# A change to a kernel

A Trainium2 kernel in raw Bass. Each change is traced through the code before it is run; then its result is given, and at the end why.

## The inputs

From the reference program:

~~~python
D_MODEL = 1024
BATCH = 1
SEQ = 1024
DEPTH = 2
GRID_W = 64
D_ATTN = D_MODEL // 2
D_HGRN = D_MODEL // 4
D_CONV = D_MODEL - D_ATTN - D_HGRN
HEAD_DIM = 64
N_HEADS = D_ATTN // HEAD_DIM
N_KV_HEADS = 2
KV_GROUP = N_HEADS // N_KV_HEADS
ROPE_THETA = 10000.0
Q_BLOCK = 128
HGRN_HEAD_DIM = 64
HGRN_HEADS = D_HGRN // HGRN_HEAD_DIM
HGRN_CHUNK = 64
F_MIN = 1e-6
CONV_WIDTH = 31
CONV_PAD = (CONV_WIDTH - 1) // 2
D_FF = ((8 * D_MODEL // 3 + 255) // 256) * 256
EPS = 1e-6
LN_EPS = 1e-5
SPLITS = (D_ATTN, N_KV_HEADS * HEAD_DIM, N_KV_HEADS * HEAD_DIM,
          D_HGRN, D_HGRN, D_HGRN, D_HGRN, D_HGRN, D_CONV, D_CONV)
D_IN_PROJ = int(sum(SPLITS))
SPLIT_IDX = tuple(int(c) for c in np.cumsum(SPLITS)[:-1])
kernel_name = "hybrid_attn_hgrn2_conformer_encoder"
_drawn_inputs = setup_inputs
def setup_inputs(seed: int = 0) -> dict:
    key = jax.random.key(seed)
    ks = jax.random.split(key, 24)
    f32 = jnp.float32
    def gain(k, shape):
        return 1.0 + 0.02 * jax.random.normal(k, shape, f32)
    def bias(k, shape):
        return 0.02 * jax.random.normal(k, shape, f32)
    def dense(k, shape, fan_in):
        return jax.random.normal(k, shape, f32) * fan_in ** -0.5
    return {
        "x": jax.random.normal(ks[0], (BATCH, SEQ, D_MODEL), f32),
        "mix_norm_w": gain(ks[1], (DEPTH, D_MODEL)),
        "w_in": dense(ks[2], (DEPTH, D_MODEL, D_IN_PROJ), D_MODEL),
        "q_norm_w": gain(ks[3], (DEPTH, HEAD_DIM)),
        "k_norm_w": gain(ks[4], (DEPTH, HEAD_DIM)),
        "hgrn_lb_logits": 0.5 * jax.random.normal(ks[5], (DEPTH, 2, D_HGRN), f32),
        "hgrn_gnorm_w": gain(ks[6], (DEPTH, HGRN_HEAD_DIM)),
        "conv_dw_w": dense(ks[7], (DEPTH, CONV_WIDTH, D_CONV), CONV_WIDTH),
        "conv_dw_b": bias(ks[8], (DEPTH, D_CONV)),
        "conv_ln_w": gain(ks[9], (DEPTH, D_CONV)),
        "conv_ln_b": bias(ks[10], (DEPTH, D_CONV)),
        "conv_pw_w": dense(ks[11], (DEPTH, D_CONV, D_CONV), D_CONV),
        "conv_pw_b": bias(ks[12], (DEPTH, D_CONV)),
        "attn_out_norm_w": gain(ks[13], (DEPTH, D_ATTN)),
        "conv_out_norm_w": gain(ks[14], (DEPTH, D_CONV)),
        "w_out": dense(ks[15], (DEPTH, D_MODEL, D_MODEL), D_MODEL),
        "ffn_norm_w": gain(ks[16], (DEPTH, D_MODEL)),
        "w_gate": dense(ks[17], (DEPTH, D_MODEL, D_FF), D_MODEL),
        "w_up": dense(ks[18], (DEPTH, D_MODEL, D_FF), D_MODEL),
        "w_down": dense(ks[19], (DEPTH, D_FF, D_MODEL), D_FF),
    }
def setup_inputs(seed=0):
    import zlib
    import numpy as np
    out = dict(_drawn_inputs(seed))
    spreads = {}
    factors = {'q_norm_w': 4.278,
     'k_norm_w': 4.7,
     'hgrn_gnorm_w': 8.0,
     'conv_ln_w': 4.287,
     'conv_ln_b': 4.122,
     'attn_out_norm_w': 3.235,
     'conv_out_norm_w': 5.447,
     'ffn_norm_w': 3.748,
     'conv_pw_b': 4.9}
    for name, (base, spread) in spreads.items():
        noise = np.random.default_rng([zlib.crc32(name.encode()), seed]).standard_normal(out[name].shape)
        drawn = base * np.exp(spread * noise) if base else spread * noise
        out[name] = __import__('jax').numpy.asarray(drawn.astype(out[name].dtype))
    for name, factor in factors.items():
        out[name] = (out[name] * factor).astype(out[name].dtype)
    return out
~~~

## The kernel

This version passes the check below. Parts that the changes do not touch are left out, as marked.

~~~python
from contextlib import ExitStack
import numpy as np
import concourse.bass as bass
from concourse import mybir
ALU = mybir.AluOpType
ACT = mybir.ActivationFunctionType
AX = mybir.AxisListType
F32 = mybir.dt.float32
F32R = mybir.dt.float32r
U8 = mybir.dt.uint8
U32 = mybir.dt.uint32
BF16 = mybir.dt.bfloat16
P = 128
DEPTH = 2
S = 1024
D = 1024
KT = D // P
HALF = 512
HD = 64
D_ATTN, D_HGRN, D_CONV = 512, 256, 256
N_KV = 2
GRID_W = 64
ROPE_THETA = 10000.0
CONV_WIDTH = 31
PAD = CONV_WIDTH // 2
D_FF = 2816
FT = D_FF // P
# ... lines 28 to 35 stand in the diff
            6, 7, 12, 13,
            14, 15)
GROUPS = (8, 8, 6)
N_IN, N_OUT = len(IN_ORDER), D // P
JOBS = N_IN + N_OUT + sum(2 * g + N_OUT for g in GROUPS)
JOB_OUT = N_IN
JOB_FFN = JOB_OUT + N_OUT
# ... lines 43 to 51 left out
def build(nc, x_in, w8, w6, vecs, lb_in, pw_in, consts, cos_sin_in, masks_in, y):
    with ExitStack() as ctx:
        base = [16512]
        def at(name, offset, shape, dt=F32):
            return nc.alloc_sbuf_tensor_at(name, shape, dt, offset=offset)
        def sb(name, shape, dt=F32, size=4):
            off = base[0]
            n = size
            for d in shape[1:]:
                n *= d
            base[0] += (n + 31) // 32 * 32
            return at(name, off, shape, dt)
        def sem(name):
            return ctx.enter_context(nc.semaphore(name))
        X0 = base[0]
        X = sb("x_res", [P, KT, S])
        H0 = base[0]
        HH = sb("h_hi", [P, KT, S], F32R)
        HL = sb("h_lo", [P, KT, S], F32R)
        WR = sb("w_raw", [P, 2, KT, P])
        WH = sb("w_hi", [P, 2, KT, P], F32R)
        WL = sb("w_lo", [P, 2, KT, P], F32R)
        cst = sb("consts", [P, NCONST])
        vec_all = sb("vec_all", [P, DEPTH, NVEC])
# ... lines 76 to 82 stand in the diff
        lb = sb("lb", [P, 8])
        small = sb("small", [P, 16])
        negmax = sb("negmax", [P, 64])
# ... lines 86 to 92 stand in the diff
        AL = at("act_lo", A0 + 32768, [P, 8, S], F32R)
        T0 = at("tmp0", A0 + 65792, [P, S])
        T1 = at("tmp1", A0 + 65792 + 4096, [P, S])
        cos_sin = at("cos_sin", A0 + 65792, [P, 2, S])
        cos, sin = cos_sin[:, 0, :], cos_sin[:, 1, :]
# ... lines 98 to 104 stand in the diff
        SN = at("gate_k", A0 + 8448 + 16384, [P, 4, S])
        QV = at("hgrn_qv", A0 + 8448 + 32768, [P, 4, S])
        G = at("hgrn_g", A0 + 8448 + 49152, [P, 2, S])
        QKV = at("qkv", X0, [P, 6, S])
        CA = at("conv_acc", X0 + 24576, [P, 2, S])
        RQ = at("rope_rs", A0 + 8448, [P, S])
# ... lines 111 to 130 stand in the diff
        KLL = at("k_lo", off, [P, N_KV, S], F32R); off += 8192
        QS = at("q_stack", off, [P, 2, HALF], F32R); off += 4096
        assert off <= H0 + 65536 - 8192
        off = A0 + 8448
        VST = at("v_stack", off, [P, KT, N_KV, 2, HD], F32R); off += 8192
        PTH = at("pt_hi", off, [P, 2, HALF], F32R); off += 4096
        PTL = at("pt_lo", off, [P, 2, HALF], F32R); off += 4096
        OT = at("o_tmp", off, [HD, HALF]); off += 2048
# ... lines 139 to 142 left out
        B01 = ctx.enter_context(nc.psum_tensor("b01", [P, 2, HALF], F32))
        B23 = ctx.enter_context(nc.psum_tensor("b23", [P, 2, HALF], F32))
        B45 = ctx.enter_context(nc.psum_tensor("b45", [P, 2, HALF], F32))
        B67 = ctx.enter_context(nc.psum_tensor("b67", [P, 2, HALF], F32))
        JP = (B01, B23)
        def flat(t):
            return t[:, :, :].rearrange("p a b -> p (a b)")
# ... lines 150 to 170 left out
        s_rsq = sem("rope_square")
        s_rst = sem("rope_stat")
        s_rrt = sem("rope_root")
        s_rn = sem("rope_normed")
        s_rr = sem("rope_rotated")
        s_rd = sem("rope_done")
        s_dw = sem("dw_step")
# ... lines 178 to 197 stand in the diff
        s_kq = sem("k_split_hi")
        s_kl2 = sem("k_split_lo")
        s_kd = sem("k_dup")
        s_vt = sem("v_transposed")
        s_vh = sem("v_hi")
        s_vl = sem("v_lo")
        s_qh = sem("q_hi")
        s_ql2 = sem("q_lo")
        s_as = sem("attn_scores")
        s_mx = sem("attn_max")
        s_ex = sem("attn_exp")
        s_ri = sem("attn_rinv")
        s_pn = sem("attn_p_pool")
        s_pm = sem("attn_p_dve")
        s_pt = sem("attn_pt")
        s_pth = sem("attn_pt_hi")
        s_ptl = sem("attn_pt_lo")
        s_pv = sem("attn_pv")
        s_ot = sem("attn_o_lo")
        s_oo = sem("attn_o_done")
        def wait_alone(eng, s, value):
# ... lines 219 to 231 stand in the diff
            sp.dma_start(X[:, :, :], x_in).then_inc(s_x, 16)
            for dst, src in ((cst[:], consts), (vec_all[:], vecs), (lbl[:], lb_in), (pw_all[:], pw_in),
                             (mask_f32[:], masks_in)):
                sp.dma_start(dst, src).then_inc(s_const, 16)
            for s in counters:
                sp.sem_inc(s, 1)
# ... lines 238 to 240 left out
            def stream(l, jobs, first_job, first_block, src):
                kt = src.shape[2] // P
                view = src.rearrange("j p (k c) -> j p k c", k=kt)
                with sp.Fori(0, jobs // 2) as j:
                    for slot in range(2):
                        blk = first_block + 2 * j + slot
# ... lines 247 to 261 left out
        def _(pool):
            pool.memset(small[:, 8:9], 0.0).then_inc(s_split, 1)
            pool.memset(small[:, 9:10], 0.0).then_inc(s_split, 1)
            def split(slot, job):
                ge(pool, s_whi, job + 1)
                pool.tensor_tensor(WL[:, slot, :, :], WR[:, slot, :, :], WH[:, slot, :, :].bitcast(F32),
                                   ALU.subtract).then_inc(s_split, 1)
            split(0, 0)
            def splits(l, first_job, jobs):
                with pool.Fori(0, jobs // 2) as j:
                    split(1, l * JOBS + first_job + 2 * j + 1)
                    split(0, l * JOBS + first_job + 2 * j + 2)
            with pool.Fori(0, DEPTH) as l:
# ... lines 275 to 293 stand in the diff
                    pool.tensor_scalar(PB[:, u % 2, 0, :], PB[:, u % 2, 0, :], rinv[:, n:n + 1], None,
                                       ALU.mult).then_inc(s_pn, 1)
                splits(l, JOB_OUT, N_OUT)
                first = JOB_FFN
                pairs = 0
                for gi, g in enumerate(GROUPS):
                    with pool.Fori(0, g) as j:
# ... lines 301 to 304 left out
                        pool.tensor_tensor(AL[:, bass.ds(j, 1), :].rearrange("p o s -> p (o s)"), T1[:, :],
                                           AH[:, bass.ds(j, 1), :].rearrange("p o s -> p (o s)").bitcast(F32),
                                           ALU.subtract).then_inc(s_al, 1)
# ... lines 308 to 311 left out
        def _(act):
            def round_hi(slot, job, count, done):
                act.wait_ge(s_raw[slot], count)
                ge(act, s_job, done)
                act.copy(WH[:, slot, :, :], WR[:, slot, :, :]).then_inc(s_whi, 1)
            round_hi(0, 0, 16, 0)
            def next_hi(par, pair, job):
                ge(act, s_job, job)
                if par == 0:
                    act.wait_ge(s_raw[1], (pair + 1) * 16)
                    act.copy(WH[:, 1, :, :], WR[:, 1, :, :]).then_inc(s_whi, 1)
                else:
                    act.wait_ge(s_raw[0], (pair + 2) * 16)
                    act.copy(WH[:, 0, :, :], WR[:, 0, :, :]).then_inc(s_whi, 1)
# ... lines 326 to 332 left out
            def norm_hi(l, n):
                ge(act, s_stat, l * 2 + n + 1)
                act.activation(RS[:, :], flat(B45), ACT.Sqrt, bias=small[:, 1:2], scale=1.0 / D).then_inc(s_root, 1)
# ... lines 336 to 357 left out
            act.activation(lbl[:, :, :], lbl[:, :, :], ACT.Exp).then_inc(s_lbe, 1)
            with act.Fori(0, DEPTH) as l:
                norm_hi(l, 0)
                act.dma_start(cos_sin[:, :, :], cos_sin_in).then_inc(s_rope, 16)
                def to_qkv(j, par, ps):
                    act.copy(QKV[:, bass.ds(2 * j + par, 1), :].rearrange("p o s -> p (o s)"), ps).then_inc(s_free[par], 1)
# ... lines 364 to 370 left out
                for t in range(5):
                    ge(act, s_rst, l * 5 + t)
                    act.activation(RQ2[:, :], QKV[:, t, :], ACT.Square).then_inc(s_rsq, 1)
                    ge(act, s_rst, l * 5 + t + 1)
                    ge(act, s_rn, l * 5 + t)
                    act.activation(RQ[:, :], flat(B45), ACT.Sqrt, bias=small[:, 2:3] if t < 4 else small[:, 1:2],
                                   scale=1.0 if t < 4 else 1.0 / HD).then_inc(s_rrt, 1)
                def gates(j, par, ps):
                    i = bass.ds(2 * j + par, 1)
                    act.activation(SF[:, i, :].rearrange("p o s -> p (o s)"), ps, ACT.Sigmoid)
                    act.activation(SN[:, i, :].rearrange("p o s -> p (o s)"), ps, ACT.Sigmoid,
                                   scale=-1.0).then_inc(s_free[par], 1)
                ge(act, s_rd, l * 5 + 5)
                job_pairs(l, 10, 4, gates, gates)
                def to_qv(j, par, ps):
                    act.copy(QV[:, bass.ds(2 * j + par, 1), :].rearrange("p o s -> p (o s)"), ps).then_inc(s_free[par], 1)
                job_pairs(l, 14, 4, to_qv, to_qv)
                def to_g(j, par, ps):
                    act.activation(G[:, par, :], ps, ACT.Silu).then_inc(s_free[par], 1)
                job_pairs(l, 18, 2, to_g, to_g)
# ... lines 391 to 420 stand in the diff
                    act.activation(NR[:, t, :], flat(ps), ACT.Sqrt, bias=small[:, 1:2],
                                   scale=1.0 / HD).then_inc(s_ta, 1)
                ge(act, s_tv, tv + 2)
                act.activation(SQT[:, 0:2, :], CA[:, :, :], ACT.Square).then_inc(s_ta, 1)
                ge(act, s_tp, tp + 4)
                act.activation(NR[:, 0, :], flat(B23), ACT.Sqrt, bias=small[:, 3:4],
                               scale=1.0 / D_CONV).then_inc(s_ta, 1)
# ... lines 428 to 431 left out
                ins.then_inc(s_ta, 1)
# ... lines 433 to 437 left out
                ins.then_inc(s_ta, 1)
                ge(act, s_tp, tp + 6)
                act.activation(NR[:, 0, :], flat(B01), ACT.Sqrt, bias=small[:, 1:2],
                               scale=1.0 / D_CONV).then_inc(s_ta, 1)
                act.drain()
                for g in range(N_KV):
                    act.copy(KHH[64 * g:64 * g + 64, g, :], QKV[64 * g:64 * g + 64, 4, :]).then_inc(s_kq, 1)
                act.drain()
                for g in range(N_KV):
                    o = 64 - 64 * g
                    act.copy(KHH[o:o + 64, g, :], KHH[64 * g:64 * g + 64, g, :].bitcast(F32)).then_inc(s_kd, 1)
                ge(act, s_kl2, l * 2 + 2)
                for g in range(N_KV):
                    o = 64 - 64 * g
                    act.copy(KLL[o:o + 64, g, :], KLL[64 * g:64 * g + 64, g, :].bitcast(F32)).then_inc(s_kd, 1)
                ge(act, s_vt, l + 1)
                act.copy(VST[:, :, :, 0, :], B67[:, :, :].rearrange("p a (b g e) -> p (a b) g e", g=N_KV, e=HD)).then_inc(s_vh, 1)
                def q_hi(u):
# ... lines 456 to 459 left out
                    act.copy(QS[r, u % 2, :], QKV[r, t, h * HALF:(h + 1) * HALF]).then_inc(s_qh, 1)
# ... lines 461 to 492 left out
                for n, (k, src) in enumerate(MIX):
                    if n == 4:
                        ge(act, s_tp, tp + 7)
                        act.activation(NR[:, 0, :], flat(B45), ACT.Sqrt, bias=small[:, 1:2],
                                       scale=1.0 / D_ATTN).then_inc(s_ta, 1)
# ... lines 498 to 501 left out
                    act.copy(HH[:, k, :], src).then_inc(s_mh, 1)
# ... lines 503 to 505 left out
                first, pairs = JOB_FFN, 0
                for gi, g in enumerate(GROUPS):
                    with act.Fori(0, g) as j:
# ... lines 509 to 513 left out
                        act.activation(T0[:, :], flat(B01), ACT.Silu).then_inc(s_free[0], 1)
# ... lines 515 to 517 left out
                        act.copy(AH[:, bass.ds(j, 1), :].rearrange("p o s -> p (o s)"), T1[:, :]).then_inc(s_ah, 1)
# ... lines 519 to 528 left out
        def _(dve):
            SUB, MUL, ADD = ALU.subtract, ALU.mult, ALU.add
            def mul(out, a, b):
                return dve.tensor_tensor(out, a, b, MUL)
            dve.memset(small[:, 1:2], EPS)
            dve.memset(small[:, 2:3], EPS * HD)
# ... lines 535 to 542 stand in the diff
                dve.drain()
                ge(dve, s_sq, i + 1)
                dve.tensor_tensor(ACC[:, :], ACC[:, :], SQ[:, :], ADD).then_inc(s_acc, 1)
            dve.wait_ge(s_x, 16)
            for k in range(KT):
                add_square(k)
# ... lines 549 to 558 left out
            dve.tensor_copy(small[:, 8:9], ll[:, 0, 0:1]).then_inc(s_small, 1)
# ... lines 560 to 605 left out
            with dve.Fori(0, DEPTH) as l:
# ... lines 607 to 618 left out
                def glu(j, par, ps):
                    ge(dve, s_free[0], l * (JOBS // 2) + 3 + j + 1)
                    u = U[:, bass.ds(j, 1), PAD:PAD + S].rearrange("p o s -> p (o s)")
                    dve.tensor_tensor(u, ps, u, MUL).then_inc(s_free[1], 1)
                job_pairs(l, 6, 4, None, glu)
                dve.wait_ge(s_rope, (l + 1) * 16)
                for t in range(5):
# ... lines 626 to 629 left out
                    dve.scalar_tensor_tensor(src, src, col("qn" if t < 4 else "kn"), RQ[:, :], MUL, MUL).then_inc(s_rn, 1)
# ... lines 631 to 634 left out
                    dve.tensor_tensor(src, src, RT[:, :], ADD).then_inc(s_rd, 1)
                dve.drain()
                for w in range(CONV_WIDTH):
                    for t in range(2):
# ... lines 639 to 645 left out
                        ins.then_inc(s_dw, 1)
                dve.drain()
                for par in range(2):
                    ge(dve, s_free[par], l * (JOBS // 2) + 7)
                for dt in range(4):
                    dve.tensor_scalar(SF[:, dt, :], SF[:, dt, :], lb[:, 4 + dt:5 + dt], lb[:, dt:dt + 1], MUL, ADD)
                    dve.tensor_scalar(SN[:, dt, :], SN[:, dt, :], lb[:, 4 + dt:5 + dt], None, MUL)
# ... lines 653 to 660 stand in the diff
                for dt in range(4):
                    run = SF[:, dt, :] if dt < 2 else SF[:, dt, ::-1]
# ... lines 663 to 729 stand in the diff
                dve.reciprocal(NR[:, :, :], NR[:, :, :])
                dve.drain()
                dve.scalar_tensor_tensor(HO[:, :, :], HO[:, :, :], col("hgn"), NR[:, :, :], MUL, MUL)
                dve.drain()
                mul(HO[:, :, :], HO[:, :, :], G[:, :, :]).then_inc(s_tv, 1)
                ge(dve, s_tp, tp + 3)
                for t in range(2):
                    ins = dve.scalar_tensor_tensor(CA[:, t, :], flat(B01), -1.0 / D_CONV, CA[:, t, :], MUL, ADD)
                ins.then_inc(s_tv, 1)
# ... lines 739 to 743 left out
                ins.then_inc(s_tv, 1)
# ... lines 745 to 749 left out
                ins.then_inc(s_tv, 1)
                dve.drain()
                ge(dve, s_kq, l * 2 + 2)
                for g in range(N_KV):
                    r = slice(64 * g, 64 * g + 64)
                    dve.tensor_tensor(KLL[r, g, :], QKV[r, 4, :], KHH[r, g, :].bitcast(F32), SUB).then_inc(s_kl2, 1)
                ge(dve, s_vh, l + 1)
                dve.tensor_tensor(VST[:, :, :, 1, :], B67[:, :, :].rearrange("p a (b g e) -> p (a b) g e", g=N_KV, e=HD),
                                  VST[:, :, :, 0, :].bitcast(F32), SUB).then_inc(s_vl, 1)
                def q_lo(u):
# ... lines 760 to 762 left out
                    dve.tensor_tensor(QS[o, u % 2, :], QKV[r, t, h * HALF:(h + 1) * HALF],
                                      QS[r, u % 2, :].bitcast(F32), SUB).then_inc(s_ql2, 1)
                def o_sum(u):
                    t, par, h = u // 4, (u // 2) % 2, u % 2
                    ge(dve, s_ot, l * 16 + u + 1)
                    dve.tensor_tensor(QKV[64 * par:64 * par + 64, t, h * HALF:(h + 1) * HALF],
                                      B67[0:64, u % 2, :], OT[:, :], ADD).then_inc(s_oo, 1)
# ... lines 770 to 824 left out
                first, pairs = JOB_FFN, 0
# ... lines 826 to 843 left out
        def _(pe):
# ... lines 845 to 849 left out
            def jobs(l, first, count, xh, xl, order, s_k, k0, each=None):
                with pe.Fori(0, count // 2) as j:
                    for par in range(2):
# ... lines 853 to 855 left out
                        last = len(order) - 1
# ... lines 857 to 869 left out
            with pe.Fori(0, DEPTH) as l:
# ... lines 871 to 874 left out
                for t in range(6):
                    if t < 5:
# ... lines 877 to 879 left out
                        full(B45, head_ones, RQ2[:, :]).then_inc(s_rst, 1)
                    if t > 0:
                        ge(pe, s_rn, l * 5 + t)
                        ge(pe, s_rd, l * 5 + t - 1)
                        full(B67, rot, QKV[:, t - 1, :]).then_inc(s_rr, 1)
                jobs(l, 10, 4, HH, HL, order, s_hl, l * 16)
                jobs(l, 14, 4, HH, HL, order, s_hl, l * 16)
# ... lines 887 to 930 stand in the diff
                full(B67, head_ones, SQT[:, 1, :]).then_inc(s_tp, 1)
                ge(pe, s_dw, (l + 1) * 2 * CONV_WIDTH)
                full(B01, ones, CA[:, 0, :], True, False)
                full(B01, ones, CA[:, 1, :], False, True).then_inc(s_tp, 1)
                ge(pe, s_ta, ta + 4)
                full(B23, ones, SQT[:, 0, :], True, False)
                full(B23, ones, SQT[:, 1, :], False, True).then_inc(s_tp, 1)
# ... lines 938 to 941 left out
                ins.then_inc(s_tp, 1)
                ge(pe, s_ta, ta + 7)
                full(B01, ones, SQT[:, 0, :], True, False)
                full(B01, ones, SQT[:, 1, :], False, True).then_inc(s_tp, 1)
# ... lines 946 to 948 left out
                ins.then_inc(s_vt, 1)
                ge(pe, s_ta, ta + 8)
                ge(pe, s_kd, (l + 1) * 4)
                def pv(v, kt):
# ... lines 953 to 963 left out
                    ins.then_inc(s_pv, 1)
                for u in range(18):
                    v = u - 1
                    for m in range(4):
# ... lines 968 to 978 left out
                        if 0 <= v < 16:
                            for kt in (2 * m, 2 * m + 1):
# ... lines 981 to 989 left out
                                ins.then_inc(s_pt, 1)
# ... lines 991 to 999 left out
                ins.then_inc(s_tp, 1)
# ... lines 1001 to 1003 left out
                first, pairs = JOB_FFN, 0
# ... lines 1005 to 1010 left out
def _tables():
# ... lines 1012 to 1015 left out
    half = HD // 2
# ... lines 1017 to 1024 left out
                a = h * 64 + q * 32 + i
                rot[a + 16, a] = -1.0
                rot[a, a + 16] = 1.0
    ones = np.ones((P, P), f)
    heads = np.zeros((P, P), f)
    heads[:64, :64] = heads[64:, 64:] = 1.0
# ... lines 1031 to 1043 stand in the diff
    from concourse.bass_utils import run_bass_kernel_spmd
    a = {k: np.asarray(v) for k, v in inputs.items()}
    def blocks(w, cols=None, rows=KT):
        n = w.shape[1] // P
        b = w.reshape(rows, P, n, P).transpose(2, 1, 0, 3).reshape(n, P, rows * P)
        return b if cols is None else b[list(cols)]
# ... lines 1050 to 1069 left out
    consts, cos_sin, masks = _tables()
# ... lines 1071 to 1087 left out
~~~

## The check

Each version is built for the chip and then run in the instruction-level simulator with its race detector on. The run must end, and the outputs must be finite and agree with the reference within bounds. A version can fail by a data race, a semaphore race, a deadlock, NaN or inf, wrong values, a read of memory that it has not written, or a refusal by the build. The simulator fills memory that was never written with NaN and refuses most reads of bytes that still belong to an earlier tile.

## Change 1, to the kernel above

~~~diff
--- before.py
+++ after.py
@@ -28,8 +28,10 @@
 EPS, LN_EPS, F_MIN = 1e-6, 1e-5, 1e-6
 C = 128
 NC = S // C
-LEVELS = 6
-BLOCKS = (128, 64, 32, 16, 8)
+STEPS = 2 * NC
+LEAF = 8
+BLOCKS = (128, 64, 32, 16)
+Q_START, Q_LEAF, RECT, K_LEAF, K_END, V_SLOT, SLOTS = 0, 1, 2, 6, 7, 8, 9
 IN_ORDER = (0, 1, 2, 3, 4, 5,
             18, 16, 19, 17,
             8, 9, 10, 11,
@@ -76,7 +78,7 @@
         vec = sb("vec", [P, NVEC])
         pw_all = sb("pw_all", [P, DEPTH, 2 * D_CONV])
         pw = sb("pw", [P, 2, D_CONV])
-        masks = sb("masks", [P, 2, LEVELS, C], U8, 1)
+        masks = sb("masks", [P, 2, 3, C], U8, 1)
         keep = sb("keep", [P, S], BF16, 2)
         lbl = sb("lb_logits", [P, DEPTH, 4])
         lb_all = sb("lb_all", [P, DEPTH, 8])
@@ -86,7 +88,7 @@
         rowsum = sb("rowsum", [P, 64])
         rinv = sb("rinv", [P, 64])
         state = sb("state", [P, 4, P])
-        dec = sb("dec", [P, 2, 2])
+        dec = sb("dec", [P, 4, 2])
         rot, ones, head_ones, ident = (cst[:, i * P:(i + 1) * P] for i in range(4))
         A0 = base[0]
         AH = at("act_hi", A0, [P, 8, S], F32R)
@@ -98,7 +100,7 @@
         SQ, ACC = T0, T1
         RS = at("rs", A0, [P, S])
         HT = at("h_tmp", A0 + 4096, [P, 3, S])
-        mask_f32 = at("mask_f32", A0, [P, 2, LEVELS, C])
+        mask_f32 = at("mask_f32", A0, [P, 2, 3, C])
         UW = 1056
         U = at("conv_u", A0, [P, 2, UW])
         SF = at("gate_b", A0 + 8448, [P, 4, S])
@@ -111,20 +113,13 @@
         RT = at("rope_t", A0 + 8448 + 4096, [P, S])
         RQ2 = at("rope_sq", A0 + 8448 + 8192, [P, S])
         off = H0
-        EX, QL, KL, KIN, QB, TOK, MS = [], [], [], [], [], [], []
-        for d in range(2):
-            EX.append(at(f"ex{d}", off, [P, 2, 7, C])); off += 7168
-            QL.append(at(f"ql{d}", off, [P, 2, LEVELS, C])); off += 6144
-            KL.append(at(f"kl{d}", off, [P, 2, LEVELS, C])); off += 6144
-            KIN.append(at(f"kin{d}", off, [P, 4, C])); off += 2048
-            QB.append(at(f"qb{d}", off, [P, 2, C])); off += 1024
-            TOK.append(at(f"tok{d}", off, [P, 4, C])); off += 2048
-            MS.append(at(f"ms{d}", off, [P, 4, C])); off += 2048
-        E2 = []
-        for d in range(2):
-            E2.append(at(f"e2{d}", off, [P, 2, 2, C])); off += 2048
-        HO = at("hgrn_o", off, [P, 2, S]); off += 8192
-        assert off <= H0 + 65536
+        EX, TOK, MS = [], [], []
+        for b in range(4):
+            EX.append(at(f"ex{b}", off, [P, SLOTS, 2, C])); off += SLOTS * 1024
+            TOK.append(at(f"tok{b}", off, [P, 2, 2, C])); off += 2048
+            MS.append(at(f"ms{b}", off, [P, 2, 2, C])); off += 2048
+        off = H0 + 65536 - 8192
+        HO = at("hgrn_o", off, [P, 2, S])
         off = H0
         PB = at("probs", off, [P, 2, 4, S]); off += 32768
         KHH = at("k_hi", off, [P, N_KV, S], F32R); off += 8192
@@ -178,20 +173,21 @@
         s_gf = sem("gate_f")
         s_gl = sem("gate_log")
         s_gb = sem("gate_sum")
-        s_d = [sem("diff_fw"), sem("diff_bw")]
-        s_e = [sem("exp_fw"), sem("exp_bw")]
-        s_ql = [sem("ql_fw"), sem("ql_bw")]
-        s_kl = [sem("kl_fw"), sem("kl_bw")]
-        s_tr = [sem("tr_fw"), sem("tr_bw")]
-        s_tok = [sem("tok_fw"), sem("tok_bw")]
+        s_hd = sem("hgrn_diff")
+        s_pd = sem("hgrn_diff_pool")
+        s_he = sem("hgrn_exp")
+        s_qm = sem("hgrn_q_mul")
+        s_km = sem("hgrn_k_mul")
+        s_tr = sem("hgrn_transposed")
+        s_tok = sem("hgrn_tok")
         s_sc = sem("hgrn_scores")
-        s_cp = sem("hgrn_scores_taken")
-        s_ho = [sem("ho_fw"), sem("ho_bw")]
-        s_hof = [sem("ho_taken_fw"), sem("ho_taken_bw")]
+        s_rc = sem("hgrn_halves_copied")
+        s_cp = sem("hgrn_masked_copied")
+        s_ho = sem("hgrn_out")
+        s_st = sem("hgrn_state")
         s_ta = sem("tail_act")
         s_tv = sem("tail_dve")
         s_tp = sem("tail_pe")
-        s_kv = [sem("kv_fw"), sem("kv_bw")]
         s_mf = sem("mix_attn_f32")
         s_mh = sem("mix_hi")
         s_ml = sem("mix_lo")
@@ -219,13 +215,24 @@
             eng.wait_ge(s, value)
             eng.sem_inc(s_passed, 1)
         counters = [s_whi, s_job, *s_free, s_acc, s_sq, s_stat, s_root, s_ht, s_hh, s_hl, s_ah, s_al, s_small, s_lbe,
-                    s_rsq, s_rst, s_rrt, s_rn, s_rr, s_rd, s_dw, s_gf, s_gl, s_gb, *s_d, *s_e, *s_ql, *s_kl, *s_tr,
-                    *s_tok, s_sc, *s_ho, *s_hof, s_ta, s_tv, s_tp, *s_kv, s_mf, s_mh, s_ml, s_kq, s_kl2, s_kd, s_vt,
-                    s_vh, s_vl, s_qh, s_ql2, s_as, s_mx, s_ex, s_ri, s_pn, s_pm, s_pt, s_pth, s_ptl, s_pv, s_ot, s_oo]
+                    s_rsq, s_rst, s_rrt, s_rn, s_rr, s_rd, s_dw, s_gf, s_gl, s_gb, s_hd, s_pd, s_he, s_qm, s_km, s_tr,
+                    s_tok, s_sc, s_rc, s_cp, s_ho, s_st, s_st, s_ta, s_tv, s_tp, s_mf, s_mh, s_ml, s_kq, s_kl2, s_kd,
+                    s_vt, s_vh, s_vl, s_qh, s_ql2, s_as, s_mx, s_ex, s_ri, s_pn, s_pm, s_pt, s_pth, s_ptl, s_pv, s_ot,
+                    s_oo]
         def ge(eng, s, count):
             eng.wait_ge(s, count + 1)
         def ge_alone(eng, s, count):
             wait_alone(eng, s, count + 1)
+        def ge_state(eng, count):
+            eng.wait_ge(s_st, count + 2)
+        def tokens(j, b):
+            n, d = 2 * j + b // 2, b % 2
+            start = n * C if d == 0 else S - C - n * C
+            return start, start + C - 1 if d == 0 else start
+        def halves(ap, size, d, later):
+            v = ap.rearrange("p t (n q) -> p t n q", q=size)
+            upper = later == (d == 0)
+            return v[:, :, :, size // 2:] if upper else v[:, :, :, :size // 2]
         block = ctx.enter_context(nc.Block())
         @block.sync
         def _(sp):
@@ -275,19 +282,45 @@
                 splits(l, 0, N_IN)
                 ge(pool, s_gb, l + 1)
                 ge_alone(pool, s_job, l * JOBS + N_IN)
-                with pool.Fori(0, NC) as i:
-                    for d in range(2):
-                        n = l * NC + i
-                        tok = bass.ds(i * C, C) if d == 0 else bass.ds(S - C - i * C, C)
-                        ge(pool, s_ho[d], n)
-                        ge_alone(pool, s_e[d], n + 1)
-                        for t in range(2):
-                            pool.tensor_tensor(KL[d][:, t, :, :], EX[d][:, t, 1:7, :],
-                                               SN[:, 2 * d + t, tok].unsqueeze(1).to_broadcast([P, LEVELS, C]),
-                                               ALU.mult)
-                        pool.tensor_tensor(KIN[d][:, 0:2, :], E2[d][:, 0, :, :], SN[:, 2 * d:2 * d + 2, tok], ALU.mult)
-                        pool.tensor_tensor(QB[d][:, :, :], E2[d][:, 1, :, :], QV[:, 0:2, tok], ALU.mult)
-                        pool.tensor_copy(KIN[d][:, 2:4, :], QV[:, 2:4, tok]).then_inc(s_kl[d], 1)
+                def exponents(j, b):
+                    start, last = tokens(j, b)
+                    d = b % 2
+                    f = SF[:, 2 * d:2 * d + 2, bass.ds(start, C)]
+                    blocks = f.rearrange("p t (n q) -> p t n q", q=LEAF)
+                    mid = LEAF // 2 - 1 + d
+                    pool.tensor_tensor(EX[b][:, K_LEAF, :, :].rearrange("p t (n q) -> p t n q", q=LEAF),
+                                       blocks[:, :, :, mid:mid + 1].to_broadcast([P, 2, C // LEAF, LEAF]), blocks,
+                                       ALU.subtract)
+                    pool.tensor_tensor(EX[b][:, K_END, :, :],
+                                       SF[:, 2 * d:2 * d + 2, bass.ds(last, 1)].to_broadcast([P, 2, C]), f,
+                                       ALU.subtract).then_inc(s_pd, 1)
+                def keys(j, b):
+                    start, _ = tokens(j, b)
+                    d, tok = b % 2, bass.ds(start, C)
+                    k = SN[:, 2 * d:2 * d + 2, tok]
+                    ge(pool, s_he, l * STEPS + 4 * j + b + 1)
+                    pool.tensor_copy(EX[b][:, V_SLOT, :, :], QV[:, 2:4, tok])
+                    pool.tensor_tensor(EX[b][:, K_LEAF:K_END + 1, :, :], EX[b][:, K_LEAF:K_END + 1, :, :],
+                                       k.unsqueeze(1).to_broadcast([P, 2, 2, C]), ALU.mult)
+                    for z, size in enumerate(BLOCKS):
+                        part = halves(EX[b][:, RECT + z, :, :], size, d, False)
+                        ins = pool.tensor_tensor(part, part, halves(k, size, d, False), ALU.mult)
+                    ins.then_inc(s_km, 1)
+                for b in range(3):
+                    exponents(0, b)
+                keys(0, 0)
+                keys(0, 1)
+                def step(j, b, ahead):
+                    if b + 3 < ahead:
+                        ge(pool, s_ho, l * STEPS + 4 * j + b)
+                        exponents(j + (b + 3) // 4, (b + 3) % 4)
+                    if b + 2 < ahead:
+                        keys(j + (b + 2) // 4, (b + 2) % 4)
+                with pool.Fori(0, STEPS // 4 - 1) as j:
+                    for b in range(4):
+                        step(j, b, 8)
+                for b in range(4):
+                    step(STEPS // 4 - 1, b, 4)
                 for u in range(16):
                     n = u * 4
                     ge_alone(pool, s_ri, l * 64 + n + 1)
@@ -391,30 +424,39 @@
                 act.drain()
                 ge(act, s_gf, l + 1)
                 act.activation(SF[:, :, :], SF[:, :, :], ACT.Ln).then_inc(s_gl, 1)
-                with act.Fori(0, NC) as i:
-                    for d in range(2):
-                        n = l * NC + i
-                        start = i * C if d == 0 else S - C - i * C
-                        tok = bass.ds(start, C)
-                        last = bass.ds(start + C - 1 if d == 0 else start, 1)
-                        ge(act, s_d[d], n + 1)
-                        ge(act, s_hof[d], n)
-                        act.activation(EX[d][:, :, 6, :], EX[d][:, :, 0, :], ACT.Exp)
-                        act.activation(EX[d][:, :, 1:6, :], EX[d][:, :, 1:6, :], ACT.Exp, scale=-1.0)
-                        act.activation(E2[d][:, 0, :, :], E2[d][:, 0, :, :], ACT.Exp, scale=-1.0)
-                        act.activation(E2[d][:, 1, :, :], SF[:, 2 * d:2 * d + 2, tok], ACT.Exp)
-                        act.activation(dec[:, d, :].unsqueeze(2), SF[:, 2 * d:2 * d + 2, last], ACT.Exp)
-                        act.drain()
-                        act.activation(EX[d][:, :, 0, :], EX[d][:, :, 0, :], ACT.Exp, scale=-1.0).then_inc(s_e[d], 1)
-                    for d in range(2):
-                        n = l * NC + i
-                        ge(act, s_tr[d], n + 1)
-                        ge(act, s_ho[d], n)
-                        act.copy(flat(TOK[d]), B67[:, d, :]).then_inc(s_tok[d], 1)
+                def decays(j, b):
+                    start, last = tokens(j, b)
+                    d, k = b % 2, l * STEPS + 4 * j + b
+                    ge(act, s_hd, k + 1)
+                    ge(act, s_pd, k + 1)
+                    act.activation(EX[b][:, Q_LEAF:K_END + 1, :, :], EX[b][:, Q_LEAF:K_END + 1, :, :], ACT.Exp)
+                    act.activation(dec[:, b, :].unsqueeze(2), SF[:, 2 * d:2 * d + 2, bass.ds(last, 1)], ACT.Exp)
+                    act.activation(EX[b][:, Q_START, :, :], SF[:, 2 * d:2 * d + 2, bass.ds(start, C)],
+                                   ACT.Exp).then_inc(s_he, 1)
+                for b in range(3):
+                    decays(0, b)
+                def step(j, b, ahead):
+                    d, k = b % 2, l * STEPS + 4 * j + b
+                    ge(act, s_tr, k + 1)
+                    act.copy(TOK[b][:, :, :, :], B45[:, :, 2 * C:].rearrange("p a (t c) -> p a t c", t=2)).then_inc(s_tok, 1)
+                    ge(act, s_sc, 3 * k + 1)
+                    for z, size in ((0, 128), (1, 64)):
+                        for first in range(0, C, size):
+                            lo, hi = slice(first, first + size // 2), slice(first + size // 2, first + size)
+                            r, c = (lo, hi) if d == 0 else (hi, lo)
+                            ins = act.copy(MS[b][r, :, :, c], B01[r, :, 2 * z * C:2 * (z + 1) * C].rearrange(
+                                "p a (t c) -> p a t c", t=2)[:, :, :, c])
+                    ins.then_inc(s_rc, 1)
+                    if b + 3 < ahead:
+                        decays(j + (b + 3) // 4, (b + 3) % 4)
+                with act.Fori(0, STEPS // 4 - 1) as j:
+                    for b in range(4):
+                        step(j, b, 8)
+                for b in range(4):
+                    step(STEPS // 4 - 1, b, 4)
                 act.drain()
                 ta, tv, tp = l * 10, l * 4, l * 7
-                ge(act, s_hof[0], (l + 1) * NC)
-                ge(act, s_hof[1], (l + 1) * NC)
+                ge_state(act, (l + 1) * STEPS)
                 act.activation(SQT[:, 0:2, :], HO[:, :, :], ACT.Square).then_inc(s_ta, 1)
                 for t, ps in ((0, B45), (1, B67)):
                     ge(act, s_tp, tp + 1 + t)
@@ -535,8 +577,6 @@
             dve.memset(small[:, 3:4], LN_EPS)
             dve.memset(small[:, 4:5], 0.0)
             dve.memset(ACC[:, :], 0.0)
-            dve.memset(small[:, 5:6], 0.0).then_inc(s_cp, 1)
-            dve.memset(small[:, 6:7], 0.0).then_inc(s_cp, 1)
             dve.drain()
             dve.memset(small[:, 7:8], 0.0).then_inc(s_small, 1)
             def add_square(i):
@@ -653,8 +693,8 @@
                 dve.drain()
                 dve.tensor_scalar(SF[:, :, :], SF[:, :, :], F_MIN, None, ALU.max).then_inc(s_gf, 1)
                 ge(dve, s_job, l * JOBS + N_IN)
-                for d in range(2):
-                    dve.memset(MS[d][:, :, :], 0.0)
+                for b in range(4):
+                    dve.memset(MS[b][:, :, :, :], 0.0)
                 dve.memset(HO[:, :, :], 0.0)
                 dve.memset(state[:, :, :], 0.0)
                 ge(dve, s_gl, l + 1)
@@ -663,67 +703,72 @@
                     ins = dve.tensor_tensor_scan(run, keep[:, :], run, 0.0, MUL, ADD)
                 dve.drain()
                 dve.memset(small[:, 7:8], 0.0).then_inc(s_gb, 1)
-                with dve.Fori(0, NC) as i:
-                    n = l * NC + i
-                    for d in range(2):
-                        start = i * C if d == 0 else S - C - i * C
-                        tok = bass.ds(start, C)
-                        b = SF[:, 2 * d:2 * d + 2, tok]
-                        ge_alone(dve, s_kl[d], n)
-                        nb = C // 4
-                        bb = b.rearrange("p t (n q) -> p t n q", q=4)
-                        ref = bb[:, :, :, 1 + d:2 + d].to_broadcast([P, 2, nb, 4])
-                        dve.tensor_tensor(EX[d][:, :, 0, :].rearrange("p t (n q) -> p t n q", q=4), ref, bb, SUB)
-                        for lev, size in enumerate(BLOCKS):
-                            nb = C // size
-                            bb = b.rearrange("p t (n q) -> p t n q", q=size)
-                            at_ref = size // 2 - 1 + d
-                            ref = bb[:, :, :, at_ref:at_ref + 1].to_broadcast([P, 2, nb, size])
-                            dve.tensor_tensor(EX[d][:, :, 1 + lev, :].rearrange("p t (n q) -> p t n q", q=size),
-                                              bb, ref, SUB)
-                        last = bass.ds(start + C - 1 if d == 0 else start, 1)
-                        dve.tensor_tensor(E2[d][:, 0, :, :], b, SF[:, 2 * d:2 * d + 2, last].to_broadcast([P, 2, C]), SUB)
-                        dve.drain()
-                        bits = EX[d][:, :, 1:6, :].bitcast(U32)
-                        dve.tensor_scalar(bits, bits, 0x7FFFFFFF, None, ALU.bitwise_and).then_inc(s_d[d], 1)
-                    for d in range(2):
-                        start = i * C if d == 0 else S - C - i * C
-                        tok = bass.ds(start, C)
-                        ge(dve, s_e[d], n + 1)
-                        for t in range(2):
-                            ins = mul(QL[d][:, t, :, :], EX[d][:, t, 0:6, :],
-                                      QV[:, t, tok].unsqueeze(1).to_broadcast([P, LEVELS, C]))
-                        ins.then_inc(s_ql[d], 1)
-                    for d in range(2):
-                        ge(dve, s_ho[d], n)
-                        for half in range(2):
-                            blk = n * 4 + 2 * d + half
-                            for c in range(6):
-                                z, t = c // 2, c % 2
-                                if z == 0:
-                                    ge(dve, s_sc, blk * 2 + t + 1)
-                                wait_alone(dve, s_cp, blk * 6 + c + 1)
-                                dve.copy_predicated(
-                                    MS[d][:, 2 * t:2 * t + 2, :],
-                                    masks[:, d, 3 * half + z, :].unsqueeze(1).to_broadcast([P, 2, C]),
-                                    JP[t][:, :, z * C:(z + 1) * C]).then_inc(s_cp, 1)
-                    for d in range(2):
-                        start = i * C if d == 0 else S - C - i * C
-                        tok = bass.ds(start, C)
-                        ge(dve, s_ho[d], n + 1)
-                        ps = B45[:, d, 0:2 * C].rearrange("p (t c) -> p t c", t=2)
-                        dve.tensor_tensor(HO[:, :, tok], ps, HO[:, :, tok], ADD)
-                        for p in range(2):
-                            r, c = slice(64 * p, 64 * p + 64), slice(64 * p, 64 * p + 64)
-                            mul(state[r, 2 * d:2 * d + 2, c], state[r, 2 * d:2 * d + 2, c],
-                                dec[r, d, :].unsqueeze(2).to_broadcast([64, 2, 64]))
-                        dve.drain()
-                        for p in range(2):
-                            r, c = slice(64 * p, 64 * p + 64), slice(64 * p, 64 * p + 64)
-                            kv = B67[r, d, 0:2 * P].rearrange("p (t c) -> p t c", t=2)[:, :, c]
-                            ins = dve.tensor_tensor(state[r, 2 * d:2 * d + 2, c], kv, state[r, 2 * d:2 * d + 2, c], ADD)
-                        dve.drain()
-                        dve.memset(small[:, 7:8], 0.0).then_inc(s_hof[d], 1)
+                def exponents(j, b):
+                    start, _ = tokens(j, b)
+                    d = b % 2
+                    f = SF[:, 2 * d:2 * d + 2, bass.ds(start, C)]
+                    blocks = f.rearrange("p t (n q) -> p t n q", q=LEAF)
+                    mid = LEAF // 2 - 1 + d
+                    dve.tensor_tensor(EX[b][:, Q_LEAF, :, :].rearrange("p t (n q) -> p t n q", q=LEAF), blocks,
+                                      blocks[:, :, :, mid:mid + 1].to_broadcast([P, 2, C // LEAF, LEAF]), SUB)
+                    for z, size in enumerate(BLOCKS):
+                        mid, nb = size // 2 - 1 + d, C // size
+                        ref = f.rearrange("p t (n q) -> p t n q", q=size)[:, :, :, mid:mid + 1]
+                        ref = ref.to_broadcast([P, 2, nb, size // 2])
+                        for later in (True, False):
+                            out, part = halves(EX[b][:, RECT + z, :, :], size, d, later), halves(f, size, d, later)
+                            one, two = (part, ref) if later else (ref, part)
+                            ins = dve.tensor_tensor(out, one, two, SUB)
+                    ins.then_inc(s_hd, 1)
+                def queries(j, b):
+                    start, _ = tokens(j, b)
+                    d = b % 2
+                    q = QV[:, 0:2, bass.ds(start, C)]
+                    ge(dve, s_he, l * STEPS + 4 * j + b + 1)
+                    mul(EX[b][:, Q_START:Q_LEAF + 1, :, :], EX[b][:, Q_START:Q_LEAF + 1, :, :],
+                        q.unsqueeze(1).to_broadcast([P, 2, 2, C]))
+                    for z, size in enumerate(BLOCKS):
+                        part = halves(EX[b][:, RECT + z, :, :], size, d, True)
+                        ins = mul(part, part, halves(q, size, d, True))
+                    ins.then_inc(s_qm, 1)
+                for b in range(3):
+                    exponents(0, b)
+                queries(0, 0)
+                queries(0, 1)
+                def step(j, b, ahead):
+                    d, k = b % 2, l * STEPS + 4 * j + b
+                    ge(dve, s_rc, k + 1)
+                    for n, (ps, m, part) in enumerate(((B23, 1, 0), (B23, 2, 1), (B45, 0, 0))):
+                        if n != 1:
+                            ge(dve, s_sc, 3 * k + 2 + n // 2)
+                        ge_alone(dve, s_cp, 3 * k + n)
+                        dve.copy_predicated(
+                            MS[b][:, :, :, :], masks[:, d, m, :].unsqueeze(1).unsqueeze(1).to_broadcast([P, 2, 2, C]),
+                            ps[:, :, 2 * part * C:2 * (part + 1) * C].rearrange("p a (t c) -> p a t c", t=2)).then_inc(s_cp, 1)
+                    if b + 3 < ahead:
+                        ge(dve, s_ho, k)
+                        exponents(j + (b + 3) // 4, (b + 3) % 4)
+                    for p in range(2):
+                        r = slice(64 * p, 64 * p + 64)
+                        mul(state[r, 2 * d:2 * d + 2, r], state[r, 2 * d:2 * d + 2, r],
+                            dec[r, b, :].unsqueeze(2).to_broadcast([64, 2, 64]))
+                    tok = bass.ds(tokens(j, b)[0], C)
+                    dve.drain()
+                    ge(dve, s_ho, k + 1)
+                    dve.tensor_tensor(HO[:, :, tok], B67[:, d, 0:2 * C].rearrange("p (t c) -> p t c", t=2),
+                                      HO[:, :, tok], ADD)
+                    for p in range(2):
+                        r = slice(64 * p, 64 * p + 64)
+                        kv = B67[r, d, 2 * C:].rearrange("p (t c) -> p t c", t=2)[:, :, r]
+                        ins = dve.tensor_tensor(state[r, 2 * d:2 * d + 2, r], kv, state[r, 2 * d:2 * d + 2, r], ADD)
+                    ins.then_inc(s_st, 1)
+                    if b + 2 < ahead:
+                        queries(j + (b + 2) // 4, (b + 2) % 4)
+                with dve.Fori(0, STEPS // 4 - 1) as j:
+                    for b in range(4):
+                        step(j, b, 8)
+                for b in range(4):
+                    step(STEPS // 4 - 1, b, 4)
                 dve.drain()
                 ta, tv, tp = l * 10, l * 4, l * 7
                 ge(dve, s_ta, ta + 3)
@@ -887,44 +932,55 @@
                 jobs(l, 18, 2, HH, HL, order, s_hl, l * 16)
                 for par in range(2):
                     ge_alone(pe, s_free[par], l * (JOBS // 2) + N_IN // 2)
-                with pe.Fori(0, NC) as i:
-                    n = l * NC + i
-                    for d in range(2):
-                        ge(pe, s_kl[d], n + 1)
-                        ge(pe, s_hof[d], n)
-                        for z in range(4):
-                            ins = pe.transpose(B67[:, d, z * C:(z + 1) * C], KIN[d][:, z, :], ident)
-                        ins.then_inc(s_tr[d], 1)
-                    for d in range(2):
-                        ge(pe, s_ql[d], n + 1)
-                        for half in range(2):
-                            for t in range(2):
-                                blk = n * 4 + 2 * d + half
-                                pe.wait_ge(s_cp, blk * 6 + t + 1)
-                                for p in range(2):
-                                    r = slice(64 * p, 64 * p + 64)
-                                    for z in range(3):
-                                        lev = 3 * half + z
-                                        kslot = 5 if lev == 0 else lev - 1
-                                        ins = pe.matmul(JP[t][:, p, z * C:(z + 1) * C], KL[d][r, t, kslot, :],
-                                                        QL[d][r, t, lev, :], start=True, stop=True)
-                                ins.then_inc(s_sc, 1)
-                    for d in range(2):
-                        ge(pe, s_tok[d], n + 1)
-                        for t in range(2):
-                            pe.matmul(B67[:, d, t * P:(t + 1) * P], TOK[d][:, t, :], TOK[d][:, 2 + t, :],
-                                      start=True, stop=True)
-                        for t in range(2):
-                            out = B45[:, d, t * C:(t + 1) * C]
-                            pe.matmul(out, state[:, 2 * d + t, :], QB[d][:, t, :], start=True, stop=False,
-                                      skip_group_check=True)
-                            if t == 0:
-                                pe.wait_ge(s_cp, (n * 2 + d + 1) * 12 + 2)
-                            for p in range(2):
-                                r = slice(64 * p, 64 * p + 64)
-                                ins = pe.matmul(out[r, :], TOK[d][:, 2 + t, r], MS[d][:, 2 * t + p, :],
-                                                start=False, stop=True, skip_group_check=True)
-                        ins.then_inc(s_ho[d], 1)
+                def scores(ps, part, b, key_slot, query_slot):
+                    for t in range(2):
+                        for p in range(2):
+                            r = slice(64 * p, 64 * p + 64)
+                            c = (2 * part + t) * C
+                            ins = pe.matmul(ps[:, p, c:c + C], EX[b][r, key_slot, t, :], EX[b][r, query_slot, t, :],
+                                            start=True, stop=True)
+                    return ins
+                def begin(j, b):
+                    k = l * STEPS + 4 * j + b
+                    ge(pe, s_km, k + 1)
+                    ge(pe, s_tok, k)
+                    for z in range(4):
+                        c = (2 + z % 2) * C
+                        ins = pe.transpose(B45[:, z // 2, c:c + C], EX[b][:, K_END + z // 2, z % 2, :], ident)
+                    ins.then_inc(s_tr, 1)
+                    ge(pe, s_qm, k + 1)
+                    ge(pe, s_rc, k)
+                    scores(B01, 0, b, RECT, RECT)
+                    scores(B01, 1, b, RECT + 1, RECT + 1).then_inc(s_sc, 1)
+                begin(0, 0)
+                def step(j, b, ahead):
+                    d, k = b % 2, l * STEPS + 4 * j + b
+                    ge(pe, s_cp, 3 * k)
+                    scores(B23, 0, b, RECT + 2, RECT + 2)
+                    scores(B23, 1, b, RECT + 3, RECT + 3).then_inc(s_sc, 1)
+                    ge(pe, s_tok, k + 1)
+                    scores(B45, 0, b, K_LEAF, Q_LEAF).then_inc(s_sc, 1)
+                    ge_state(pe, k - 1)
+                    for t in range(2):
+                        pe.matmul(B67[:, d, (2 + t) * C:(3 + t) * C], TOK[b][:, 0, t, :], TOK[b][:, 1, t, :],
+                                  start=True, stop=True)
+                    for t in range(2):
+                        pe.matmul(B67[:, d, t * C:(t + 1) * C], state[:, 2 * d + t, :], EX[b][:, Q_START, t, :],
+                                  start=True, stop=False, skip_group_check=True)
+                    if b + 1 < ahead:
+                        begin(j + (b + 1) // 4, (b + 1) % 4)
+                    ge(pe, s_cp, 3 * k + 3)
+                    for t in range(2):
+                        for p in range(2):
+                            r = slice(64 * p, 64 * p + 64)
+                            ins = pe.matmul(B67[r, d, t * C:(t + 1) * C], TOK[b][:, 1, t, r], MS[b][:, p, t, :],
+                                            start=False, stop=True, skip_group_check=True)
+                    ins.then_inc(s_ho, 1)
+                with pe.Fori(0, STEPS // 4 - 1) as j:
+                    for b in range(4):
+                        step(j, b, 8)
+                for b in range(4):
+                    step(STEPS // 4 - 1, b, 4)
                 ta, tv, tp = l * 10, l * 4, l * 7
                 ge(pe, s_ta, ta + 1)
                 full(B45, head_ones, SQT[:, 0, :]).then_inc(s_tp, 1)
@@ -1031,13 +1087,13 @@
     consts = np.concatenate([rot, ones, heads, np.eye(P, dtype=f)], axis=1)
     cos_sin = np.stack([np.cos(ang), np.sin(ang)], axis=1).astype(f)
     s, t = np.meshgrid(np.arange(C), np.arange(C), indexing="ij")
-    masks = np.zeros((P, 2, LEVELS, C), f)
+    masks = np.zeros((P, 2, 3, C), f)
     for d in range(2):
         first, later = (s, t) if d == 0 else (t, s)
-        masks[:, d, 0] = (s // 4 == t // 4) & (first <= later)
-        for lev, size in enumerate(BLOCKS):
+        masks[:, d, 0] = (s // LEAF == t // LEAF) & (first <= later)
+        for n, size in ((1, 32), (2, 16)):
             same = s // size == t // size
-            masks[:, d, 1 + lev] = same & (first % size < size // 2) & (later % size >= size // 2)
+            masks[:, d, n] = same & (first % size < size // 2) & (later % size >= size // 2)
     return consts, cos_sin, masks
 def kernel(**inputs):
     import concourse.bacc as bacc
~~~

### Trace

1. Hunks, in order.
 - Constants: `STEPS = 16`, `LEAF = 8`, four `BLOCKS`, nine EX slots.
 - `masks`: 3 levels instead of 6. `dec`: [P,4,2]. `mask_f32` follows.
 - Buffers at H0: `EX`, `TOK`, `MS`, each times four; `HO` at H0+57344.
 - Semaphores: single `s_hd, s_pd, s_he, s_qm, s_km, s_tr, s_tok, s_sc, s_rc, s_cp, s_ho, s_st`; `s_st` stands twice in `counters`. Helpers `ge_state`, `tokens`, `halves`.
 - Pool: `exponents` and `keys`, run ahead by 3 and 2 steps.
 - ACT: `decays`, the TOK copy out of B45, the MS rectangle copies out of B01, and the tail wait `ge_state`.
 - DVE: the two `s_cp` memsets go; four MS memsets; `exponents`, `queries`, three masked copies, the state update.
 - PE: `scores`, `begin`, `step` on B01, B23, B45, B67.
 - Tables: masks for leaf 8 and sizes 32 and 16.

2. Space. EX is 9·2·128·4 = 9216 bytes and equals `SLOTS * 1024`. TOK and MS take 2048 each. Four sets take 4·13312 = 53248 bytes, below 57344 where `HO` starts. `masks` shrinks. `dec` grows by 16 bytes. This closes.

3. Decay mathematics. For d=0, size 128, `mid` = 63: the later half is `part - ref` and the earlier is `ref - part`, both at most 0. For d=1, `mid` = 64, the later half is the lower one, and both differences are again at most 0. A leaf of 8 has `mid` 3 or 4, so its exponents span at most four gate logs, at worst about 55, and exp of that is finite. An unmasked product could be larger. Sizes 128 and 64 are taken as rectangles, 32 and 16 as masks 1 and 2, and the leaf as mask 0, so every pair is covered once. This likely closes.

4. Do the counts deadlock? Initial values are one, and two for `s_st`, which matches `count + 2`.
 - Start: DVE `exponents` 0..2 bring `s_hd` to 3 counts, Pool brings `s_pd` to 3, ACT gives three `s_he`, Pool `keys` 0,1 give `s_km` 2, DVE gives `s_qm` 2.
 - PE `begin(0)`: `s_km` 1, `s_tok` 0, `s_tr` 1, `s_sc` 1. ACT step 0 then gives `s_tok` 1, waits `s_sc` 1, gives `s_rc` 1.
 - PE step 0: `s_cp` 0, then `s_sc` 2, then 3 after `s_tok` 1. `ge_state(pe, -1)` is a wait for 1, met. `begin(1)` needs km 2, tok 1, qm 2, rc 1, all available.
 - DVE step 0: rc 1; sc 2, 2, 3; cp 3; `exponents` 3; PE sees cp 3 and gives `s_ho` 1.
 - Middle, k=5: sc 16 from `begin`, then 17 and 18. DVE waits 3·5+2 = 17 and 18. `begin(6)` needs qm 7, given by `queries(6)` in DVE step 4.
 - Last, k=15: no look-ahead, cp 48, ho 16, st 16.
 No cycle appears in the printed waits.

5. EX, TOK and dec slots. Step k+3 reuses the slot of step k-1. DVE and Pool wait `ge(..., s_ho, k)`, which means step k-1's last matmul has finished, and ACT waits for `s_hd` and `s_pd`. `dec` of step k-1 was read by DVE before that step's drain. This closes.

6. Banks B01 and B23. `begin(k+1)` writes B01 after `ge(pe, s_rc, k + 1)`, ACT's last read of it. B23 is written after `ge(pe, s_cp, 3 * k)`, DVE's last read of step k-1. Both close.

7. Banks B45. Both banks hold the leaf scores in columns 0:256 and the transposes in 256:512. DVE reads the leaf scores in the third `copy_predicated` of step k, which gives `s_cp` 3k+3. PE, after the leaf scores of step k, goes to `begin(k+1)`, whose transposes into `B45[:, z // 2, c:c + C]` wait only for `s_km` k+2 and `s_tok` k+1. Is DVE's read done by then? The wait `ge(pe, s_cp, 3 * k + 3)` stands after `begin`, so nothing orders them. The columns are disjoint, but the Trainium skill's PSUM page states that two engines in one bank and quadrant at once collide whatever the columns. ACT's `B45[:, :, 2 * C:]` read for k+1 may also meet DVE's leaf read. This is an unordered bank conflict.

8. The `state` buffer. PE in step k reads it:
 `pe.matmul(B67[:, d, t * C:(t + 1) * C], state[:, 2 * d + t, :], EX[b][:, Q_START, t, :], ...)`,
 after `scores(B45, ...)` has given `s_sc` 3k+3. DVE in step k writes it:
 `mul(state[r, 2 * d:2 * d + 2, r], state[...], dec[r, b, :]...)`.
 Which DVE wait before that line covers PE's read? The waits are `s_rc` k+1, `s_sc` 3k+2 and 3k+3, its own `s_cp`, and `ge(dve, s_ho, k)`. With k=0: rc 1, sc 3, cp 2, ho 0. The last PE event among them is the leaf score matmul, issued before the state matmuls. `ge(dve, s_ho, k + 1)`, which does cover the read, stands after the `mul` and the drain. At k=5: sc 18 and ho 5, and PE's reads of `state[:, 2..3, :]` are still unordered with the write to the same bytes. At k=15 the `exponents` wait is gone as well, leaving sc 48 alone. Could an indirect path help? ACT signals that DVE waits for here rest on `begin(k)` or earlier. No path exists. This is a data race on SBUF on every step, and PE could read a state already decayed.

9. Other direction: the DVE update of step k-2 (same d) against PE's read in step k. `ge_state(pe, k - 1)` covers it, since `ins.then_inc(s_st, 1)` sits on the last add. B67 bank d is safe likewise: DVE's reads of step k-2 are before that increment, and step k-1 uses the other bank.

10. Written bits in B67 bank d. PE now issues state matmul t=0 with `start=True`, then t=1 with `start=True`, and only later the `start=False` matmuls for both t. The Trainium skill's PSUM page states that a first matmul clears the bits of the whole 2 KiB bank over the quadrants written. So t=1 clears t=0's bits, and the first later matmul onto t=0 overwrites the carried state's share. The replaced code finished t=0 before starting t=1. From k=2 on, when state is not zero, `HO[:, 0, tok]` loses its inter-chunk part. The kv columns have no later accumulation and keep their data. This is a further fault, of values.

11. Remaining places. MS: DVE's masked copies come after `s_rc`, so ACT's rectangles are ordered with them; the unmasked area keeps zeros from the memsets. ACT partition slices start at 0, 32, 64, 96. Pool touches SBUF only. The tail wait `ge_state(act, (l + 1) * STEPS)` covers the last HO add.

12. Weighing. The state race (step 8) exists from the first step, on every schedule, in the ordering sense, and a race detector meets it before outputs are compared. The B45 bank conflict (step 7) is of the same class. The lost partial sums of step 10 would give wrong values if the run reached its end. The forecast is a data race, with wrong values as the second choice.

Verdict before the run: it fails with a data race (chance of passing: 3 in 100).

### Result

The version failed with a data race.

~~~text
PsumBankConflict: PSUM bank conflict (core 0): DVE READ(b45) and the earlier PE WRITE(b45) both use PSUM bank 4, partitions 0-31, and nothing orders them: the earlier instruction is PE instruction #1012 and engine DVE is only synchronized with PE instructions through #1006.
Prior Instruction I-6561 :  PE Matmult out=[dt.float32@b45_set+384:[[1024, 128], [1, 128]]] in=[dt.float32@consts_55_set+384:[[512, 128], [1, 128]], dt.float32@ex1_92_set+1920:[[2304, 128], [1, 128]]] start_tensor_calc=True stop_tensor_calc=True is_transpose=True tile_size=(128, 128) tile_position=(0, 0) 
Current Instruction I-3632 : DVE CopyPredicated out=[dt.float32@ms0_91_set:[[512, 128], [1, 512]]] in=[dt.uint8@masks_60_set:[[768, 128], [0, 2], [0, 2], [1, 128]], dt.float32@b45_set:[[1024, 128], [512, 2], [1, 256]]]  update:S[hgrn_masked_copied]++1
~~~

## Trying a fix

Step 7 found this fault: PE #1012 is `begin(1)`'s transpose z=1 from `ex1` into bank 4, DVE's read is step 0's leaf copy into `ms0`, and #1006 is where DVE's knowledge of PE ends. Steps 8 and 10 found two further faults, mended here too.

~~~diff
--- before.py
+++ after.py
@@ -749,4 +749,5 @@
                         ge(dve, s_ho, k)
                         exponents(j + (b + 3) // 4, (b + 3) % 4)
+                    ge(dve, s_ho, k + 1)
                     for p in range(2):
                         r = slice(64 * p, 64 * p + 64)
@@ -755,5 +756,4 @@
                     tok = bass.ds(tokens(j, b)[0], C)
                     dve.drain()
-                    ge(dve, s_ho, k + 1)
                     dve.tensor_tensor(HO[:, :, tok], B67[:, d, 0:2 * C].rearrange("p (t c) -> p t c", t=2),
                                       HO[:, :, tok], ADD)
@@ -965,11 +965,8 @@
                         pe.matmul(B67[:, d, (2 + t) * C:(3 + t) * C], TOK[b][:, 0, t, :], TOK[b][:, 1, t, :],
                                   start=True, stop=True)
+                    ge(pe, s_cp, 3 * k + 3)
                     for t in range(2):
                         pe.matmul(B67[:, d, t * C:(t + 1) * C], state[:, 2 * d + t, :], EX[b][:, Q_START, t, :],
                                   start=True, stop=False, skip_group_check=True)
-                    if b + 1 < ahead:
-                        begin(j + (b + 1) // 4, (b + 1) % 4)
-                    ge(pe, s_cp, 3 * k + 3)
-                    for t in range(2):
                         for p in range(2):
                             r = slice(64 * p, 64 * p + 64)
@@ -977,4 +974,6 @@
                                             start=False, stop=True, skip_group_check=True)
                     ins.then_inc(s_ho, 1)
+                    if b + 1 < ahead:
+                        begin(j + (b + 1) // 4, (b + 1) % 4)
                 with pe.Fori(0, STEPS // 4 - 1) as j:
                     for b in range(4):
~~~

The transposes now follow the wait for 3k+3 masked copies, so the leaf read is over. The decay follows `s_ho` k+1, and each t finishes its sum before the next `start=True`. No count changes, and `begin(k+1)` needs only `s_km` and `s_qm` given in step k-1 and `s_tok` and `s_rc` given in step k, so no cycle arises. The remaining risk is a further fault hidden behind the early stop, in the tail or the values. Chance of passing: 82 in 100.

The patched version passed the check.

The run confirms the four hunks, which make three mends, only together: the check passes, and the patched version was not run on a chip. The patch cures the fault but orders more than the reported conflict needs: `begin`, the state products and DVE's decay now come later. `begin`'s B01 scores did not need the later place. The state and written-bit mends were not tested alone. "given in step k-1" fails at the first step of each layer, where the prologue gives both counts.

## Why change 1 failed

The deciding rule, in the message and on the Trainium skill's PSUM page, goes by bank and quadrant, not by columns.

Before the change the transposes went to B67, after `ge(pe, s_hof[d], n)`, which covered DVE's last reads of that bank. DVE's masked copies read B01 and B23, whose next scores waited for `s_cp`.

A chip could be harmed: by that page, an overlap raises `PSUM_COLLISION` and the colliding read mostly returns wrong data.

The trace in hindsight. The forecast was right. Step 7 decided it, with the exact pair.

Step 12 ranks "The state race (step 8)" first. The B45 conflict was reported, and in DVE's code the leaf copy stands before the state `mul`.

Step 4 has "sc 2, 2, 3". The waits are 2 and 3; n = 1 has none.

Step 8 has "leaving sc 48 alone" at k = 15. `s_rc` 16 and the `s_cp` waits remain, though none covers the state read.

The state race of step 8 and the cleared written bits of step 10 follow from the code and the PSUM page, but no run showed either.

To carry over. When a rewrite moves matmuls or transposes in a PSUM bank that another engine also reads or writes, check that waits order each pair of accesses by two engines to one bank and quadrant, even when the columns are disjoint.
